# A change to a kernel

A Trainium2 kernel in Tile. Each change is traced through the code before it is run; then its result is given, and at the end why.

## The inputs

From the reference program:

~~~python
D_MODEL = 1024
BATCH = 1
SEQ = 1024
DEPTH = 1
MEM_LEN = 256
EPS = 1e-6
GLA_HEADS = 4
GLA_DK = 64
GLA_DV = 128
GLA_RANK = 16
GLA_TAU = 16.0
GLA_CHUNK = 64
SWA_HEADS = 8
SWA_KV_HEADS = 2
SWA_DH = 64
WINDOW = 128
REL_BUCKETS = 32
REL_MAX_DIST = 128
CROSS_HEADS = 4
CROSS_DH = D_MODEL // CROSS_HEADS
D_FF = 2816
CONV_WIDTH = 3
GLA_KW = GLA_HEADS * GLA_DK
GLA_VW = GLA_HEADS * GLA_DV
SWA_QW = SWA_HEADS * SWA_DH
SWA_KVW = SWA_KV_HEADS * SWA_DH
D_MIX = GLA_VW + SWA_QW
IN_SPLITS = (GLA_KW, GLA_KW, GLA_VW, GLA_VW, GLA_RANK, SWA_QW, SWA_KVW, SWA_KVW)
D_IN = 2320
kernel_name = "hybrid_gla_swa_parallel_heads"
_drawn_inputs = setup_inputs
def setup_inputs(seed: int = 0) -> dict:
    key = jax.random.key(seed)
    ks = jax.random.split(key, 24)
    f32 = jnp.float32
    def nrm(k, shape, scale):
        return jax.random.normal(k, shape, f32) * scale
    def gain(k, shape):
        return 1.0 + 0.02 * jax.random.normal(k, shape, f32)
    return {
        "x": nrm(ks[0], (BATCH, SEQ, D_MODEL), 1.0),
        "mem": nrm(ks[1], (BATCH, MEM_LEN, D_MODEL), 1.0),
        "norm_mix": gain(ks[2], (DEPTH, D_MODEL)),
        "w_in": nrm(ks[3], (DEPTH, D_MODEL, D_IN), D_MODEL ** -0.5),
        "w_alpha": nrm(ks[4], (DEPTH, GLA_RANK, GLA_KW), GLA_RANK ** -0.5),
        "b_alpha": nrm(ks[5], (DEPTH, GLA_KW), 0.1),
        "gla_gain": gain(ks[6], (DEPTH, GLA_DV)),
        "rel_bias": nrm(ks[7], (REL_BUCKETS, SWA_HEADS), 0.5),
        "sinks": nrm(ks[8], (DEPTH, SWA_HEADS), 0.5),
        "w_out": nrm(ks[9], (DEPTH, D_MIX, D_MODEL), D_MIX ** -0.5),
        "norm_cross": gain(ks[10], (DEPTH, D_MODEL)),
        "norm_mem": gain(ks[11], (DEPTH, D_MODEL)),
        "w_q_c": nrm(ks[12], (DEPTH, D_MODEL, D_MODEL), D_MODEL ** -0.5),
        "w_k_c": nrm(ks[13], (DEPTH, D_MODEL, D_MODEL), D_MODEL ** -0.5),
        "w_v_c": nrm(ks[14], (DEPTH, D_MODEL, D_MODEL), D_MODEL ** -0.5),
        "w_o_c": nrm(ks[15], (DEPTH, D_MODEL, D_MODEL), D_MODEL ** -0.5),
        "norm_ffn": gain(ks[16], (DEPTH, D_MODEL)),
        "w_up": nrm(ks[17], (DEPTH, D_MODEL, 2 * D_FF), D_MODEL ** -0.5),
        "conv_w": nrm(ks[18], (DEPTH, CONV_WIDTH, 2 * D_FF), CONV_WIDTH ** -0.5),
        "conv_b": nrm(ks[19], (DEPTH, 2 * D_FF), 0.01),
        "w_down": nrm(ks[20], (DEPTH, D_FF, D_MODEL), D_FF ** -0.5),
        "norm_final": gain(ks[21], (D_MODEL,)),
    }
def setup_inputs(seed=0):
    import zlib
    import numpy as np
    out = dict(_drawn_inputs(seed))
    spreads = {}
    factors = {'norm_mix': 3.032,
     'b_alpha': 2.792,
     'gla_gain': 6.208,
     'sinks': 28.939,
     'norm_cross': 8.0,
     'norm_mem': 8.0,
     'norm_ffn': 12.017,
     'conv_b': 24.029,
     'norm_final': 7.523}
    for name, (base, spread) in spreads.items():
        noise = np.random.default_rng([zlib.crc32(name.encode()), seed]).standard_normal(out[name].shape)
        drawn = base * np.exp(spread * noise) if base else spread * noise
        out[name] = __import__('jax').numpy.asarray(drawn.astype(out[name].dtype))
    for name, factor in factors.items():
        out[name] = (out[name] * factor).astype(out[name].dtype)
    return out
~~~

## The kernel

This version passes the check below. Parts that the changes do not touch are left out, as marked.

~~~python
import itertools
import math
from contextlib import ExitStack, contextmanager
import numpy as np
import concourse.bass as bass
import concourse.tile as tile
from concourse import mybir
from concourse.masks import make_identity
F32 = mybir.dt.float32
F32R = mybir.dt.float32r
BF16 = mybir.dt.bfloat16
I32 = mybir.dt.int32
# ... lines 13 to 15 left out
DRAM = bass.MemoryType.DRAM
P = 128
T = 1024
D = 1024
NT = T // P
NK = D // P
MEM = 256
# ... lines 23 to 26 left out
NREL = 383
# ... lines 28 to 44 left out
class Layer:
    def __init__(self, ctx, tc, a, out):
        self.tc, self.nc, self.a, self.out = tc, tc.nc, a, out
        e = ctx.enter_context
        self.const = e(tc.tile_pool(name="const", bufs=1))
        self.tiny = e(tc.tile_pool(name="tiny", bufs=3))
        self.dram = e(tc.tile_pool(name="dram", bufs=1, space=DRAM))
# ... lines 52 to 56 left out
    def pool(self, name, side="left"):
        with self.tc.tile_pool(name=name, bufs=1, side=side, reuse_waits="tile") as p:
            yield lambda tag, shape=(P, T), dt=F32, bufs=1: p.tile(list(shape), dt, name=self.name(tag), tag=tag,
                                                                  bufs=bufs)
    def wslot(self, s, shape=(P, NK, P)):
        return self.wnew("w", shape, F32R, NW)
    def stage(self, shape=(P, NK, P)):
        return self.wnew("st", shape, F32, 3)
    def small(self, s, shape, dt=F32, bufs=3):
        return self.tiny.tile(list(shape), dt, name=self.name(s), tag=s, bufs=bufs)
# ... lines 67 to 69 left out
    def banks(self, **roles):
        with self.tc.tile_pool(name=self.name("psum"), bufs=1, space=PSUM, reuse_waits="tile") as self.psum:
            self.roles = roles
            yield
    def bank(self, role):
        return self.psum.tile([P, 512], F32, name=self.name("ps" + role), tag=role, bufs=self.roles[role])
    def split(self, src, hi, lo, gain=None):
        nc = self.nc
        if gain is None:
            h = nc.scalar.copy(out=hi, in_=src)
            l = nc.vector.tensor_tensor(out=lo, in0=src, in1=hi.bitcast(F32), op=ALU.subtract)
        else:
            h = nc.scalar.mul(out=hi, in_=src, mul=gain)
            l = nc.vector.scalar_tensor_tensor(out=lo, in0=src, scalar=gain, in1=hi.bitcast(F32),
                                               op0=ALU.mult, op1=ALU.subtract)
        return h, l
    def load(self, pieces, shape=(P, NK, P), alloc=None, parts=1, gains=None):
        st = self.fetch(pieces, shape)
# ... lines 88 to 91 left out
        hi, lo = alloc("wh", shape), alloc("wl", shape)
# ... lines 93 to 96 left out
    def fetch(self, pieces, shape=(P, NK, P)):
        st = self.stage(shape)
        for dst, src in pieces:
# ... lines 100 to 104 left out
    def load_cols(self, w, c0, gains=None):
        return self.load(self.columns(w, c0), gains=gains)
    def mm3(self, out, lh, ll, rh, rl, start, stop):
        mm = self.nc.tensor.matmul
        mm(out, lhsT=lh, rhs=rh, start=start, stop=False)
        mm(out, lhsT=lh, rhs=rl, start=False, stop=False)
        mm(out, lhsT=ll, rhs=rh, start=False, stop=stop)
    def proj_t(self, w, act, evac, order=range(NK), role="F"):
        hi, lo = w
        order = list(order)
        for h in range(2):
            ps = self.bank(role)
            for k in order:
                xh, xl = act(k, h)
                self.mm3(ps, hi[:, k], lo[:, k], xh, xl, k == order[0], k == order[-1])
            evac(slice(512 * h, 512 * h + 512), ps)
# ... lines 121 to 145 left out
    def broadcast_rows(self, cols, bc, halves=(0, 1), role="O"):
# ... lines 147 to 154 left out
        ps = self.bank("O")
# ... lines 156 to 158 left out
        sl = slice(4 * half, 4 * half + 4)
        self.rsqrt(r[:, sl], ps[:, sl], D, 4)
    def rstd_of_sum(self, sq):
        nc = self.nc
        ps = self.bank("O")
        for i in range(NT):
            nc.tensor.matmul(ps[:, i:i + 1], lhsT=sq[:, i * P:(i + 1) * P], rhs=self.ones[:, 0:1],
                             start=True, stop=True)
        r = self.small("rstd", [P, NT])
        self.rsqrt(r, ps[:, :NT], D, NT)
        return r
# ... lines 170 to 175 left out
        self.ident = const.tile([P, P], F32, name="ident")
# ... lines 177 to 189 left out
        at = 0
        for nm, src, n in group:
# ... lines 192 to 194 left out
        ps = self.bank("O")
# ... lines 196 to 210 left out
    def v(self, nm, i=0):
        c = self.col[nm] + i
        return self.vec[:, c:c + 1]
# ... lines 214 to 220 left out
        ps = self.bank("O")
# ... lines 222 to 224 left out
        line = self.dram.tile([8, NREL], F32, name="line")
# ... lines 226 to 231 left out
        src = skew[:, 127:127 + P * (NREL - 1)].rearrange("h (q i) -> q h i", i=NREL - 1)
        self.bias = [new("bias", [P, 4, 256], bufs=2) for _ in range(2)]
# ... lines 234 to 237 left out
        ps = self.bank("O")
# ... lines 239 to 263 left out
        parts = [[new("wg", [P, 3, MEM], F32R, 8) for _ in range(2)] for _ in range(3)]
# ... lines 265 to 278 left out
        k_d = self.k_d = self.dram.tile([4, P, T], F32, name="k_d")
        v_d = self.v_d = self.dram.tile([4, P, T], F32, name="v_d")
        wv = a["w_v_c"][0].rearrange("(kt p) c -> p kt c", p=P)
        weights, banks, keys = {}, [], []
# ... lines 283 to 340 left out
        for k, (hi, lo) in enumerate(self.x):
# ... lines 342 to 361 left out
    def row_tile(self, i, weights, evac, role="F"):
        n, hs, ls = weights
        ps = self.bank(role)
        tk = slice(i * P, (i + 1) * P)
# ... lines 366 to 373 left out
        def evac(i, ps):
            r = self.rstd[:, i:i + 1]
            nc.scalar.mul(out=self.ga[:, i], in_=ps[:, 0:16], mul=r)
            for d, c in ((self.sv, 16), (self.gva, 144)):
                nc.vector.tensor_scalar(out=d[:, i], in0=ps[:, c:c + P], scalar1=r, scalar2=None, op0=ALU.mult)
# ... lines 379 to 394 left out
        st = [load_weights(0, 3), load_weights(3, 6)]
# ... lines 396 to 404 left out
        def transposed(i, k):
            tk = slice(i * P, (i + 1) * P)
            ps = self.bank("S").rearrange("p (k t) -> p k t", k=4)
            for q in range(4):
                nc.tensor.transpose(ps[:, q], xr[i][:, (k + q) * P:(k + q + 1) * P], self.ident)
            self.split(ps, xh[:, k:k + 4, tk], xl[:, k:k + 4, tk])
# ... lines 411 to 419 left out
        with self.tc.manual_schedule(engines={e.PE, e.DVE, e.Activation}):
# ... lines 421 to 448 left out
        def evac(i, ps):
            self.nc.vector.tensor_scalar(out=self.gvb[i // 2][:, i % 2], in0=ps[:, :n],
                                         scalar1=self.rstd[:, i:i + 1], scalar2=None, op0=ALU.mult)
        ps = [self.bank(r) for r in "FFS"]
# ... lines 453 to 470 left out
        for _ in self.cols_parts(t, w, scale):
# ... lines 472 to 474 left out
        hi, lo = w
# ... lines 476 to 487 left out
        first = [self.load_cols(w, 256, self.mix_gains(0, NK))]
# ... lines 489 to 505 left out
        self.sq = []
# ... lines 507 to 519 left out
        nc.scalar.copy(out=wal, in_=wf)
# ... lines 521 to 527 left out
        at = new("prob", [96, T], F32R, 4)
        halves = [slice(0, 512), slice(512, 1024)]
# ... lines 530 to 573 left out
        nc.scalar.copy(out=self.ke[:, g].rearrange("p i c -> p (i c)"), in_=pk)
# ... lines 575 to 623 left out
        with self.tc.manual_schedule(engines={mybir.EngineType.DVE, mybir.EngineType.Activation}):
# ... lines 625 to 697 left out
        ps = [self.bank("S").rearrange("p (q t v) -> p q t v", q=2, t=2) for _ in range(2)]
# ... lines 699 to 706 left out
    def gla_states(self, i, state, ps, new, between=None):
# ... lines 708 to 735 left out
    def gla_products(self, i, states):
        mm = self.nc.tensor.matmul
        po = [self.bank("F").rearrange("p (n v) -> p n v", n=4) for _ in range(2)]
        for q in range(2):
            for t in range(2):
                for p in range(2):
                    first = q == t == 0
                    mm(po[p][:, 2 * q + t], lhsT=self.att2[:, p, 2 * q + t], rhs=self.gla_v(i + q, 2 * t + p),
                       start=first, stop=False, skip_group_check=not first)
        for q in range(2):
            for t in range(2):
                for c, p in ((0, 0), (1, 1), (0, 1), (1, 0)):
                    pr = slice(64 * p, 64 * p + 64)
# ... lines 749 to 752 left out
    def gla_norm(self, po, new, after=None):
        nc = self.nc
        ssq = self.small("gssq", [P, 8])
        for p in range(2):
            sq = new("lse", [P, 512], bufs=2).rearrange("p (n v) -> p n v", n=4)
# ... lines 758 to 771 left out
    def gla_gated(self, i, o, new):
        nc = self.nc
        tk = slice(i * P, (i + 2) * P)
        gated = []
        for u in range(2):
            pt = self.bank("S").rearrange("p (t q) -> p t q", t=2)
# ... lines 778 to 786 left out
    def gla_split(self, i, gated):
        sl = slice((i % 4) * P, (i % 4 + 2) * P)
        for u in range(2):
            hi, lo = self.og[u][i // 4]
            self.split(gated[u], hi[:, :, sl], lo[:, :, sl])
    def swa(self, new, fill):
        nc = self.nc
        self.ow_d = self.dram.tile([2, 2, 2, P, T], F32, name="ow_d")
        with self.tc.manual_schedule(engines={mybir.EngineType.PE}):
            probs, last = self.swa_softmax(0, new)
            for b in range(NT):
                done = probs
                if b < NT - 1:
                    probs, last = self.swa_softmax(b + 1, new)
# ... lines 801 to 809 left out
    def swa_softmax(self, b, new):
# ... lines 811 to 814 left out
        ps = [[self.bank("S").rearrange("p (t k) -> p t k", t=2) for _ in range(2)] for _ in range(2)]
        for u in range(2):
            for t in range(2):
                for g in range(2):
                    pr = slice(64 * g, 64 * g + 64)
                    nc.tensor.matmul(ps[u][g][:, t, :nk], lhsT=self.sq[2 * u + t][pr, q], rhs=self.sk[pr, k0:k0 + nk],
                                     start=True, stop=True)
        probs = []
        for u in range(2):
            prob = new("prob", [P, 4, 256], bufs=4)
            mx = self.small("mx", [P, 4])
# ... lines 826 to 837 left out
            den = self.small("den", [P, 4])
            for n in range(4):
                last = nc.scalar.activation(out=prob[:, n, :nk], in_=prob[:, n, :nk], func=AF.Exp,
                                            bias=nm[:, n:n + 1], accum_out=den[:, n:n + 1])
# ... lines 842 to 850 left out
        return probs, last
    def swa_transposed(self, b, probs, new):
        nc = self.nc
        out = []
        for j in range(self.swa_keys(b)[1] // P):
            for g in range(2):
                pp = self.bank("S").rearrange("p (n q) -> p n q", n=4)
                for u in range(2):
                    for t in range(2):
                        nc.tensor.transpose(pp[:, 2 * u + t], probs[u][:, 2 * g + t, j * P:(j + 1) * P], self.ident)
                pts = new("pts", [P, 512], bufs=9)
                nc.scalar.copy(out=pts, in_=pp.rearrange("p n q -> p (n q)"))
                out.append(pts)
        return out
    def swa_values(self, b, pts, new):
# ... lines 866 to 868 left out
        po = self.bank("O")
        for j in range(nb):
            for g in range(2):
                nc.tensor.matmul(po[64 * g:64 * g + 64], lhsT=self.sv[:, k0 // P + j, 64 * g:64 * g + 64],
                                 rhs=pts[2 * j + g], start=j == 0, stop=j == nb - 1)
        ow = [new("pts", [P, 512], F32R, 9) for _ in range(2)]
        self.split(po, *ow)
        for s, t in enumerate(ow):
            for u in range(2):
                dst = self.ow_d[s, u, b // 4].rearrange("p (t q) -> p t q", t=2)[:, :, (b % 4) * P:(b % 4 + 1) * P]
                src = t[:, 256 * u:256 * u + 256].bitcast(F32).rearrange("p (t q) -> p t q", t=2)
                nc.gpsimd.dma_start(out=dst, in_=src)
    def swa_mix(self):
        for h in range(2):
            for u in range(2):
                hi, lo = (self.xnew("x", [P, 2, 512], F32R, 16) for _ in range(2))
                for t in range(2):
                    self.mix[4 + 2 * u + t, h] = (hi[:, t], lo[:, t])
# ... lines 887 to 940 stand in the diff
                return tuple(hcnew("act0", [P, 2, 512], F32R, 8) for _ in range(2))
            if n == "s3" or (n, q) in (("a22", 0), ("s2", 0)):
# ... lines 943 to 958 stand in the diff
                split("a21", q, x0, t1)
                yield
            for q in (0, 2):
                split("a11", q, x0, t0)
                yield
            split("a12", 0, x1, t0)
            yield
            split("a22", 0, x1, t1)
            yield
            for q in (0, 2):
                sums(q, a21, a11, a21, sub)
                split("s3", q, x0, t1)
                yield
            sums(0, a21, a22, a21, sub)
            sums(0, a22, a21, a11, add)
            yield
            split("s2", 0, x0, t1)
            yield
            sums(0, a12, a12, a21, sub)
            split("s4", 0, x1, t0)
            yield
        def middle():
            split("a12", 2, x1, t0)
            yield
        def late():
            split("a22", 2, x1, t1)
            yield
            sums(2, a21, a22, a21, sub)
            sums(2, a22, a21, a11, add)
            yield
            split("s2", 2, x0, t1)
            sums(2, a12, a12, a21, sub)
            yield
            split("s1", 0, x1, t1)
            split("s1", 2, x1, t1)
            yield
# ... lines 995 to 1073 stand in the diff
        for step in range(2):
            with self.tc.issue_after(marks[0].ins), self.tc.issue_after(marks[1].ins):
                w = next(weights)
            for _ in range(2 if step == 0 else 3):
                next(late, None)
        return w
    def out_weights(self, j, new):
        def room(tag, shape, dt, bufs):
            return new("pt", [P, 2, 512], F32R, 4).rearrange("p a c -> p (a c)").rearrange("p (k c) -> p k c", c=P)
        def halves():
            t = room(None, None, None, None)
            return iter((t[:, 0:4], t[:, 4:8]))
        return self.block_weights(self.a["w_o_c"][0], 2 * j * P, (2 * j + 1) * P, room, halves, j == 1)
    def out_add(self, x, sl, ps, tmp):
        nc = self.nc
        nc.vector.tensor_tensor(out=x, in0=ps, in1=x, op=ALU.add)
        if sl.start not in self.started:
            self.started.append(sl.start)
            nc.scalar.activation(out=self.ss[:, sl], in_=x, func=AF.Square)
        else:
            sq = tmp("sq", [P, 512], bufs=1)
            nc.scalar.activation(out=sq, in_=x, func=AF.Square)
            nc.vector.tensor_tensor(out=self.ss[:, sl], in0=self.ss[:, sl], in1=sq, op=ALU.add)
    def out_tiles(self, o8):
        for _ in range(2):
            self.h2.append(o8("o8", bufs=8))
            self.nc.sync.dma_start(out=self.h2[-1], in_=self.h1_d[len(self.h2) - 1])
# ... lines 1101 to 1107 stand in the diff
                banks[c, h] = self.bank("F")
            (wh, wl), act = w[c], self.wo[f"a{h + 1}{kh + 1}"]
            for q in range(4):
                self.mm3(banks[c, h], wh[:, 4 * kh + q], wl[:, 4 * kh + q], *act[q], kh == q == 0, kh == 1 and q == 3)
# ... lines 1112 to 1118 stand in the diff
        product(1, 1, 1)
        yield
    def out_pair(self, j, weights, h, tmp, role, order, between):
        nc = self.nc
        tt, mm = nc.vector.tensor_tensor, nc.tensor.matmul
        b11, b21, b22, w1, w2, w3, w4 = weights
        left = dict(zip("1234567", (b11, b21, b22, w4, w1, w2, w3)))
        right = dict(zip("1234567", (self.wo[n] for n in ("a11", "a12", "s4", "a22", "s1", "s2", "s3"))))
        banks = [self.bank(role) for _ in range(3)]
        at = dict(zip(order, (0, 1, 0, 2, 0, 2, 0) if j == 1 else (0, 1, 2, 0, 1, 2, 0)))
        t0, t1 = slice(0, 512), slice(512, 1024)
        v1, u2, s5 = (tmp("c", [P, 512], bufs=3) for _ in range(3))
        def product(n):
            ps = banks[at[n]]
            new = n in "1456"
            for q in range(4):
                for i, (l, r) in enumerate(((0, 0), (0, 1), (1, 0))):
                    mm(ps, lhsT=left[n][l][:, q], rhs=right[n][q][r], start=new and q == 0 and i == 0,
                       stop=new and q == 3 and i == 2, skip_group_check=not new)
            return ps
        def out(i, sl, ps, u=None):
            if u is not None:
                tt(out=u, in0=ps, in1=u, op=ALU.add)
                ps = u
            self.out_add(h[i][:, sl], sl, ps, tmp)
        for n in order:
            ps = product(n)
            if n == "1":
                nc.scalar.copy(out=v1, in_=ps)
            elif n == "2":
                out(0, t0, ps)
            elif n == "3":
                out(1, t0, ps, u2)
            elif n == "5":
                nc.scalar.copy(out=s5, in_=ps)
            elif n == "6":
# ... lines 1155 to 1165 left out
        ps = self.bank("T")
# ... lines 1167 to 1170 left out
        nc.scalar.copy(out=t, in_=ps)
        nc.gpsimd.dma_start(out=self.h2_d[4 * half:4 * half + 4, :, tile * P:(tile + 1) * P].rearrange("i p c -> p i c"),
                            in_=t)
    def cross_out(self, new, tmp, o8, weights, bc):
# ... lines 1175 to 1184 left out
        def turn(j, which):
            hi, lo = (new("q", [P, 2, 512], F32R, 8) for _ in range(2)) if which[0] == 0 else u.pop()
# ... lines 1187 to 1212 left out
        for j in range(1, last + 1):
# ... lines 1214 to 1218 left out
            if j == last - 1:
                weights = [weights, self.plain_weights(0)]
                weights, plain = weights
        turn(last, (1,))
        banks = [self.bank("F") for _ in range(2)]
# ... lines 1224 to 1228 left out
        for k in range(NK):
            hi, lo = u[k // 2]
# ... lines 1231 to 1234 left out
    def ffn_norm(self, anew, hcnew, bc):
        self.ab = {}
        for h, kh in ((1, 0), (1, 1), (0, 0), (0, 1)):
            sl = slice(512 * h, 512 * h + 512)
            if (h, kh) == (1, 0):
                parts = [self.act_part(hcnew, 1) for _ in range(2)]
# ... lines 1241 to 1250 left out
    def ffn_sums(self):
        tt = self.nc.vector.tensor_tensor
        t0, t1 = slice(0, 512), slice(512, 1024)
        self.s = [[] for _ in range(4)]
        for q in range(4):
            x0, x1 = self.h2[q], self.h2[4 + q]
# ... lines 1257 to 1262 left out
    def ffn_split_sums(self, hcnew, which):
        for n, half in which:
            parts = [self.act_part(hcnew, half) for _ in range(2)]
# ... lines 1266 to 1271 left out
    def up_plain(self, w, new, us=None):
        done = us is not None
        us = us or [new("uy", bufs=4) for _ in range(2)]
        for h in range(done, 2):
            banks = [self.bank(role) for role in "FS"]
# ... lines 1277 to 1283 left out
        def halves():
            return iter([wnew("w2", [P, 4, P], F32R, 4) for _ in range(2)])
        _, _, weights = self.block_weights(self.a["w_up"][0], j * P, DFF + j * P, wnew, halves)
        return weights
    def block_weights(self, w, cg, cv, wnew, halves, t14_first=False):
        nc = self.nc
        tt = nc.vector.tensor_tensor
        src = w.rearrange("(kt p) c -> p kt c", p=P)
        g, v = self.stage(), self.stage()
        nc.sync.dma_start(out=g, in_=src[:, :, cg:cg + P])
        nc.sync.dma_start(out=v, in_=src[:, :, cv:cv + P])
        def parts(t, slot):
            hi, lo = slot(), slot()
            self.split(t, hi, lo)
            return [(hi[:, c:c + 4], lo[:, c:c + 4]) for c in range(0, t.shape[1], 4)]
        lo4, hi4 = slice(0, 4), slice(4, 8)
        b11, b21 = parts(g, lambda: self.wslot("w"))
        yield
        b22 = halves()
        b22, = parts(v[:, hi4], lambda: next(b22))
        tt(out=g[:, lo4], in0=v[:, lo4], in1=g[:, lo4], op=ALU.subtract)
        tt(out=v[:, lo4], in0=v[:, hi4], in1=v[:, lo4], op=ALU.subtract)
        tt(out=v[:, hi4], in0=v[:, hi4], in1=g[:, lo4], op=ALU.subtract)
        tt(out=g[:, hi4], in0=g[:, hi4], in1=v[:, hi4], op=ALU.subtract)
        if t14_first:
            t1, t4 = parts(g, lambda: self.wslot("w"))
            yield
        t3, t2 = parts(v, lambda: wnew("wx", [P, NK, P], F32R, 2))
        if not t14_first:
            yield
            t1, t4 = parts(g, lambda: self.wslot("w"))
        yield b11, b21, b22, t1, t2, t3, t4
    def up_winograd(self, j, weights, new, xnew):
        nc = self.nc
        tt = nc.vector.tensor_tensor
        b11, b21, b22, t1, t2, t3, t4 = weights
        s1, s2, s3, s4 = self.s
        def product(ps, b, a, first):
            for q in range(4):
                for n, (l, r) in enumerate(((0, 0), (0, 1), (1, 0))):
                    nc.tensor.matmul(ps, lhsT=b[l][:, q], rhs=a[q][r], start=first and q == 0 and n == 0,
                                     stop=first and q == 3 and n == 2, skip_group_check=not first)
        ug, uv = new("uy", bufs=4), new("uy", bufs=4)
        v1, u2, u3 = (xnew("c", [P, 512], bufs=4) for _ in range(3))
        p1, p6, p5 = (self.bank("FS"[j % 2]) for _ in range(3))
        t0, t1s = slice(0, 512), slice(512, 1024)
        product(p1, b11, self.ab[0, 0], True)
        nc.scalar.copy(out=v1, in_=p1)
        product(p6, t2, s2, True)
        tt(out=u2, in0=p6, in1=v1, op=ALU.add)
        product(p1, b21, self.ab[0, 1], False)
        nc.scalar.copy(out=ug[:, t0], in_=p1)
        product(p6, t3, s3, False)
        tt(out=u3, in0=p6, in1=v1, op=ALU.add)
        product(p5, t1, s1, True)
        tt(out=uv[:, t1s], in0=p5, in1=u3, op=ALU.add)
        product(p1, t4, self.ab[1, 1], True)
        tt(out=ug[:, t1s], in0=p1, in1=u3, op=ALU.add)
        product(p5, b22, s4, False)
        tt(out=uv[:, t0], in0=p5, in1=u2, op=ALU.add)
# ... lines 1344 to 1362 left out
        slots = iter([lambda: pre("pre", [P, 2, 512], F32, 6)] * 6 + [lambda: hcnew("act0", [P, 2, 512], F32, 8)] * 8 +
                     [lambda: hcnew("act1", [P, 2, 512], F32, 8)] * 8 +
                     [lambda: self.dnew("res", [P, 2, 512], F32, 17)] * 17)
# ... lines 1366 to 1389 left out
    def ffn_down(self, pre, hcnew):
        nc, n = self.nc, NJ // 2
        tt = nc.vector.tensor_tensor
        sub, add, mult = ALU.subtract, ALU.add, ALU.mult
        a, b, blocks, ends, stream = self.down_loads(pre, hcnew)
        a11, a12, a21, a22 = a[0, 0], a[0, 1], a[1, 0], a[1, 1]
        b11, b12, b21, b22 = b[0, 0], b[0, 1], b[1, 0], b[1, 1]
# ... lines 1397 to 1402 left out
        def operand(src, new=None):
# ... lines 1404 to 1409 left out
        def product(ps, left, right, first, before=(), later=(), ops=(), tail=1, end=None):
# ... lines 1411 to 1461 left out
        def row_factors(t, count, c, part=None):
# ... lines 1463 to 1526 left out
        def s1(k):
# ... lines 1528 to 1532 left out
        late = [half_row(c12[i], c11[i], i, 0) for i in range(4)]
# ... lines 1534 to 1543 left out
        before = [snapshot(x[i], c22[i], 4 + i, 1) for i in range(4)]
# ... lines 1545 to 1551 left out
        def s4(k):
# ... lines 1553 to 1555 left out
        r, steps = row_factors(4, 4, 0)
# ... lines 1557 to 1593 left out
        product(y, s4, lambda k: b22[k], False, [half_row(x[i], c21[i], 4 + i, 0) for i in range(4)], later, tail=4,
                end=end)
    def run(self):
        self.mix = {}
        wstack, psums = ExitStack(), ExitStack()
        self.wnew = wstack.enter_context(self.pool("wpool", "right"))
        xs = ExitStack()
        with xs:
            self.xnew = xs.enter_context(self.pool("xpool", "right"))
            with self.pool("keep") as keep:
                psums.enter_context(self.banks(F=2, S=4, O=2))
                self.constants()
                with self.pool("p1") as new:
# ... lines 1607 to 1610 left out
                    self.vectors(self.vec_rows[7:], new, self.nc.gpsimd)
                    self.swa_bias(new)
                    self.gla_gates(keep, new)
                    self.cols_swa(new)
                    self.save_x(new)
                    self.gate_silu(self.swa(new, self.swa_fill(keep)))
                    first = self.row_weights([(640, 384)], range(4))
                with self.pool("p2") as new, self.tc.manual_schedule(engines={mybir.EngineType.PE}):
                    n, hs, ls = self.row_weights([(640, 384)], range(4, NK), lambda s, sh: new("wg", sh, F32R, 8))
                    rows = self.memory_rows()
                    self.rows_b(new, (n, first[1] + hs, first[2] + ls), self.memory_transposed(rows, new))
                    prepare, multiply = self.memory_parts(new)
                    xs.close()
                    self.xnew = xs.enter_context(self.pool("mix", "right"))
                    self.gla(new, prepare, multiply)
            hcs, o8s = ExitStack(), ExitStack()
            hcs.enter_context(self.pool("shift"))("shift", [P, 304])
# ... lines 1628 to 1641 stand in the diff
                    plain, banks = self.cross_out(new, sqnew, o8, weights, bc)
            pres = ExitStack()
            with self.pool("a", "right") as anew, self.pool("u", "right") as new, ExitStack() as wxs:
                with o8s:
                    with sqs:
                        us = [new("uy", bufs=4) for _ in range(2)]
                        for u, ps in zip(us, banks):
                            self.nc.vector.tensor_tensor(out=u[:, :512], in0=ps, in1=bc[:, :512], op=ALU.mult)
                        self.ffn_norm(anew, hcnew, bc)
                    wnew = wxs.enter_context(self.pool("wx", "right"))
                    us = self.up_plain(plain, new, us)
                    for j in range(1, NPLAIN):
                        weights = self.plain_weights(j)
                        if j == 1:
                            self.ffn_sums()
                        silu = self.ffn_up(j - 1, us, new)
                        us = self.up_plain(weights, new)
                    self.ffn_split_sums(hcnew, ((2, 0), (1, 0)))
                    weights = self.up_weights(NPLAIN, wnew)
                    self.ffn_split_sums(hcnew, ((3, 1), (4, 1)))
                    silu = self.ffn_up(NPLAIN - 1, us, new)
                pre = pres.enter_context(self.pool("pre"))
                with self.pool("xy") as xnew:
                    for j in range(NPLAIN, NJ):
# ... lines 1666 to 1668 left out
                        if j == NJ - 1:
                            down = self.ffn_down(pre, hcnew)
                            next(down)
                        silu = self.ffn_up(j, us, new)
            self.act_set(EXP_LN, silu)
            with wstack, hcs, pres, self.pool("res") as self.dnew:
                list(down)
_INS = ["x", "mem", "norm_mix", "w_in", "w_alpha", "b_alpha", "gla_gain", "rel_bias", "sinks", "w_out",
        "norm_cross", "norm_mem", "w_q_c", "w_k_c", "w_v_c", "w_o_c", "norm_ffn", "w_up", "conv_w", "conv_b",
# ... lines 1678 to 1693 left out
~~~

## The check

Each version is built for the chip and then run in the instruction-level simulator with its race detector on. The run must end, and the outputs must be finite and agree with the reference within bounds. A version can fail by a data race, a semaphore race, a deadlock, NaN or inf, wrong values, a read of memory that it has not written, or a refusal by the build. The simulator fills memory that was never written with NaN and refuses most reads of bytes that still belong to an earlier tile. Tile gives a tile its slot at its first write; tiles of one tag take their slots in the order in which the code first writes them, while other ready work may be reordered; a deadlock over slots is found when the kernel is built. The race detector takes semaphore waits and drains, with what follows from them, as order. Queue order serves between TensorE's matmuls and transposes, except in the row-tile case below; on another engine it does not order a compute instruction's write after an earlier compute instruction's read, whatever the distance. It also counts as data races, when nothing orders them, two engines on one PSUM bank and 32-partition quadrant, reads included; two matmuls from different row tiles of one tiling mode into one bank and quadrant; and two Pool instructions in which different Q7 cores both read or both write the same 16 partitions, the cores being counted from each operand's start partition. A wait on an engine's compute instruction covers its earlier compute instructions. Most reads of SBUF or PSUM bytes last written under another tensor's name are refused, padding included.

## Change 1, to the kernel above

~~~diff
--- before.py
+++ after.py
@@ -887,54 +887,62 @@
                 for s, t in enumerate((hi, lo)):
                     self.nc.sync.dma_start(out=t.bitcast(F32).rearrange("p t q -> p (t q)"), in_=self.ow_d[s, u, h])
                     yield
-    def mix_out(self, new, hcnew):
+    def mix_out(self, new, hcnew, o8):
         nc, a = self.nc, self.a
+        tt = nc.vector.tensor_tensor
+        sub, add = ALU.subtract, ALU.add
+        t0, t1 = slice(0, 512), slice(512, 1024)
         w = a["w_out"][0]
         self.h1_d = self.dram.tile([NK, P, T], F32, name="h1_d")
-        self.hc = []
+        self.xg = [o8("o8", bufs=8) for _ in range(NK)]
+        self.qa = {}
+        parts = {}
         ss = self.bc_tile("ss")
+        def block(n, q, src):
+            if q % 2 == 0:
+                parts[n] = self.act_part(hcnew, 0 if n in ("a11", "a12") else 1)
+            hi, lo = (t[:, q % 2] for t in parts[n])
+            self.split(src, hi, lo)
+            self.qa.setdefault(n, []).append((hi, lo))
         for j in range(NK):
             c = slice(j * P, (j + 1) * P)
             pieces = [(lambda t: t[:, 0:4], w[0:512, c].rearrange("(kt p) c -> p kt c", p=P))]
             for g in range(2):
                 pieces.append((lambda t, g=g: t[64 * g:64 * g + 64, 4:8],
                                w[512 + 256 * g:768 + 256 * g, c].rearrange("(kt p) c -> p kt c", p=64)))
-            if j % 2 == 0:
-                self.hc.append(self.act_pair(hcnew))
             def evac(sl, ps, j=j):
                 res = new("res", [P, 512], bufs=3)
                 nc.gpsimd.dma_start(out=res, in_=self.xt_d[j, :, sl])
-                hi, lo = self.hc[j // 2][sl.start // 512]
-                self.add_residual(ps, res, ss[:, sl], j == 0, hi[:, j % 2], lo[:, j % 2], self.v("norm_cross", j), new)
+                tt(out=res, in0=ps, in1=res, op=add)
+                x, x0, q, late = self.xg[j], self.xg[j % 4], j % 4, j >= 4
+                nc.scalar.mul(out=x[:, sl], in_=res, mul=self.v("norm_cross", j))
+                if sl.start == 0:
+                    block("a12" if late else "a11", q, x[:, t0])
+                elif late:
+                    block("a22", q, x[:, t1])
+                    tt(out=x0[:, t1], in0=x[:, t1], in1=x0[:, t1], op=sub)
+                    tt(out=x[:, t1], in0=x0[:, t1], in1=x0[:, t0], op=add)
+                    tt(out=x[:, t0], in0=x[:, t0], in1=x0[:, t1], op=sub)
+                else:
+                    tt(out=x[:, t1], in0=x[:, t0], in1=x[:, t1], op=sub)
+                    block("s3", q, x[:, t1])
+                if j == 0:
+                    nc.scalar.activation(out=ss[:, sl], in_=res, func=AF.Square)
+                else:
+                    sq = new("sq", [P, 512], bufs=2)
+                    nc.scalar.activation(out=sq, in_=res, func=AF.Square)
+                    tt(out=ss[:, sl], in0=ss[:, sl], in1=sq, op=add)
                 nc.gpsimd.dma_start(out=self.h1_d[j, :, sl], in_=res)
             with self.tc.issue_after(self.turned.ins), self.tc.issue_after(self.scaled.ins):
                 self.proj_t(self.load(pieces), lambda k, h: self.mix[k, h], evac, order=(4, 5, 6, 7, 0, 1, 2, 3),
                             role="FS"[j % 2])
         self.ss_cross = ss
     @staticmethod
-    def act_pair(new):
-        return [Layer.act_part(new, h) for h in range(2)]
-    @staticmethod
     def act_part(new, h):
         return tuple(new(f"act{h}", [P, 2, 512], F32R, 8) for _ in range(2))
-    @staticmethod
-    def paired(acts):
-        return lambda k, h: tuple(t[:, k % 2] for t in acts[k // 2][h])
-    def add_residual(self, ps, res, ss, first, hi, lo, gain, new):
-        nc = self.nc
-        nc.vector.tensor_tensor(out=res, in0=ps, in1=res, op=ALU.add)
-        if hi is not None:
-            self.split(res, hi, lo, gain)
-        if first:
-            nc.scalar.activation(out=ss, in_=res, func=AF.Square)
-        else:
-            sq = new("sq", [P, 512], bufs=2)
-            nc.scalar.activation(out=sq, in_=res, func=AF.Square)
-            nc.vector.tensor_tensor(out=ss, in0=ss, in1=sq, op=ALU.add)
     def out_operands(self, new, hcnew):
         tt = self.nc.vector.tensor_tensor
         t0, t1 = slice(0, 512), slice(512, 1024)
-        x0, x1 = self.oc[:4], self.oc[4:]
         self.wo = {n: [None] * 4 for n in ("a11", "a12", "a21", "a22", "s1", "s2", "s3", "s4")}
         def pair(n, q):
             if n in ("a11", "a12"):
@@ -943,16 +951,17 @@
                 return tuple(hcnew("act1", [P, 2, 512], F32R, 8) for _ in range(2))
             tag, bufs = ("kv", 4) if n == "s4" else ("q", 8)
             return tuple(new(tag, [P, 2, 512], F32R, bufs) for _ in range(2))
-        def split(n, q, tiles, sl):
+        def split(n, q, at, sl):
             hi, lo = pair(n, q)
             for i in range(2):
-                self.split(tiles[q + i][:, sl], hi[:, i], lo[:, i])
+                self.split(self.oc[at + q + i][:, sl], hi[:, i], lo[:, i])
                 self.wo[n][q + i] = (hi[:, i], lo[:, i])
         def sums(q, out, x, y, op):
             for i in (q, q + 1):
                 tt(out=out(i), in0=x(i), in1=y(i), op=op)
-        a11, a21 = (lambda i: x0[i][:, t0]), (lambda i: x0[i][:, t1])
-        a12, a22 = (lambda i: x1[i][:, t0]), (lambda i: x1[i][:, t1])
+        x0, x1 = 0, 4
+        a11, a21 = (lambda i: self.oc[i][:, t0]), (lambda i: self.oc[i][:, t1])
+        a12, a22 = (lambda i: self.oc[4 + i][:, t0]), (lambda i: self.oc[4 + i][:, t1])
         sub, add = ALU.subtract, ALU.add
         def early():
             for q in (0, 2):
@@ -995,79 +1004,197 @@
             split("s4", 2, x1, t0)
             yield
         return early, middle, late
-    def cross(self, new, cpnew, o8, hcnew):
+    def query_sums(self, new):
+        for n, at, sl in (("s2", 0, slice(512, 1024)), ("s1", 4, slice(512, 1024)), ("s4", 4, slice(0, 512))):
+            self.qa[n] = []
+            for q in range(0, 4, 2):
+                hi, lo = (new("sx", [P, 2, 512], F32R, 12) for _ in range(2))
+                for i in range(2):
+                    self.split(self.xg[at + q + i][:, sl], hi[:, i], lo[:, i])
+                    self.qa[n].append((hi[:, i], lo[:, i]))
+    def query_weights(self, h, new):
+        def halves():
+            return iter([new("w2", [P, 4, P], F32R, 4) for _ in range(2)])
+        _, _, weights = self.block_weights(self.a["w_q_c"][0], 2 * h * P, (2 * h + 1) * P, new, halves)
+        return weights
+    def query_pair(self, weights, order, banks, tmp, o8):
+        nc, mm = self.nc, self.nc.tensor.matmul
+        tt, add = nc.vector.tensor_tensor, ALU.add
+        b11, b21, b22, w1, w2, w3, w4 = weights
+        left = dict(zip("1234567", (b11, b21, b22, w4, w1, w2, w3)))
+        right = dict(zip("1234567", (self.qa[n] for n in ("a11", "a12", "s4", "a22", "s1", "s2", "s3"))))
+        out = [[o8("o8", dt=F32R, bufs=8) for _ in range(2)] for _ in range(2)]
+        t0, t1 = slice(0, 512), slice(512, 1024)
+        v1, u2, u3 = (tmp("c", [P, 512], bufs=3) for _ in range(3))
+        ps, first = {}, order == "1276543"
+        def put(d, sl, src):
+            self.split(src, out[d][0][:, sl], out[d][1][:, sl])
+        def summed(d, sl, x, y, to):
+            tt(out=to, in0=x, in1=y, op=add)
+            put(d, sl, to)
+        for n in order:
+            new = n in "1456" or (first and n == "7")
+            if new:
+                ps[n] = self.bank(banks[n])
+            else:
+                ps[n] = ps[{"2": "1", "7": "6", "3": "5"}[n]]
+            for q in range(4):
+                for i, (l, r) in enumerate(((0, 0), (0, 1), (1, 0))):
+                    mm(ps[n], lhsT=left[n][l][:, q], rhs=right[n][q][r], start=new and q == 0 and i == 0,
+                       stop=new and q == 3 and i == 2, skip_group_check=not new)
+            if n == "1":
+                nc.scalar.copy(out=v1, in_=ps[n])
+            elif n == "2":
+                put(0, t0, ps[n])
+            elif n == "6":
+                tt(out=u2, in0=ps[n], in1=v1, op=add)
+                if first:
+                    tt(out=u3, in0=ps["7"], in1=u2, op=add)
+            elif n == "7" and not first:
+                tt(out=u3, in0=ps[n], in1=v1, op=add)
+            elif n == "5":
+                summed(1, t1, ps[n], u3, v1)
+            elif n == "4":
+                summed(0, t1, ps[n], u3, u3)
+            elif n == "3":
+                summed(1, t0, ps[n], u2, u2)
+        return out
+    def cross_scales(self):
+        nc = self.nc
+        self.rs = self.small("rs16", [P, NT], bufs=1)
+        self.nrs = self.small("nrs16", [P, NT], bufs=1)
+        rc = self.rstd_of_sum(self.ss_cross)
+        nc.vector.tensor_scalar(out=self.rs, in0=rc, scalar1=1.0 / 16, scalar2=None, op0=ALU.mult)
+        nc.vector.tensor_scalar(out=self.nrs, in0=rc, scalar1=-1.0 / 16, scalar2=None, op0=ALU.mult)
+    def memory_load(self, src, t):
+        self.nc.sync.dma_start(out=t.bitcast(F32).rearrange("p s d m -> p (s d m)"), in_=src)
+        return t
+    def scores(self, q, kt, g):
+        ps = self.bank("S").rearrange("p (i k) -> p i k", i=2)
+        for i in range(2):
+            tk = slice((2 * g + i) * P, (2 * g + i + 1) * P)
+            for d in range(2):
+                self.mm3(ps[:, i], q[d][0][:, tk], q[d][1][:, tk], kt[:, 0, d], kt[:, 1, d], d == 0, d == 1)
+        return ps
+    def softmax(self, ps, g, cpnew):
+        nc = self.nc
+        mx = self.small("cmx", [P, 2])
+        nc.vector.tensor_reduce(out=mx, in_=ps, axis=mybir.AxisListType.X, op=ALU.max)
+        nc.vector.tensor_tensor(out=mx, in0=mx, in1=self.nrs[:, 2 * g:2 * g + 2], op=ALU.mult)
+        pr = cpnew("cp", [P, 2, MEM], bufs=3)
+        den = self.small("cden", [P, 2])
+        for i in range(2):
+            nc.scalar.activation(out=pr[:, i], in_=ps[:, i], func=AF.Exp, bias=mx[:, i:i + 1],
+                                 scale=self.rs[:, 2 * g + i:2 * g + i + 1], accum_out=den[:, i:i + 1])
+        nc.vector.reciprocal(out=den, in_=den)
+        for i in range(2):
+            nc.vector.tensor_scalar(out=pr[:, i], in0=pr[:, i], scalar1=den[:, i:i + 1], scalar2=None, op0=ALU.mult)
+        return pr
+    def queries(self, new, tmp, cpnew, kt, o8):
+        nc = self.nc
+        q_d = self.dram.tile([2, 2, 2, P, T], F32, name="q_d")
+        weights = self.query_weights(2, new)
+        self.query_sums(new)
+        q = {}
+        for n, h in enumerate((2, 3, 0, 1)):
+            order = "1276543" if n == 0 else "1627543"
+            banks = dict(zip("14567", "FFSFF" if n == 0 else "SSSS" if n == 1 else "FFFF"))
+            ready = weights
+            q[h] = self.query_pair(ready, order, banks, tmp, o8)
+            if n < 3:
+                weights = self.query_weights((2, 3, 0, 1)[n + 1], new)
+            if n == 0:
+                self.cross_scales()
+            if h > 1:
+                for d in range(2):
+                    for s in range(2):
+                        nc.gpsimd.dma_start(out=q_d[h - 2, d, s], in_=q[h][d][s].bitcast(F32))
+            if h == 0:
+                probs = {(0, g): self.softmax(self.scores(q[0], kt, g), g, cpnew) for g in range(3)}
+        return q, q_d, probs
+    def cross(self, new, cpnew, o8, hcnew, q, q_d, probs, kt):
         nc, a = self.nc, self.a
-        rs = self.small("rs16", [P, NT], bufs=1)
-        nrs = self.small("nrs16", [P, NT], bufs=1)
         self.oc = []
-        act = self.paired(self.hc)
-        for h in range(4):
-            q = [(new("q", dt=F32R, bufs=8), new("q", dt=F32R, bufs=8)) for _ in range(2)]
-            kt = new("kv", [P, 2, 2, MEM], F32R, 4)
-            vm = new("kv", [P, 2, 2, MEM], F32R, 4)
-            nc.sync.dma_start(out=kt.bitcast(F32).rearrange("p s d m -> p (s d m)"), in_=self.k_d[h])
-            nc.sync.dma_start(out=vm.bitcast(F32).rearrange("p s d m -> p (s d m)"), in_=self.v_d[h])
+        kts, vms, parts = {0: kt}, {}, {}
+        def keys(h):
+            kts[h] = self.memory_load(self.k_d[h], new("kv", [P, 2, 2, MEM], F32R, 4))
+        def memory_values(h):
+            vms[h] = self.memory_load(self.v_d[h], new("kv", [P, 2, 2, MEM], F32R, 4))
+        def reload(h):
+            q[h] = [[new("q", dt=F32R, bufs=8) for _ in range(2)] for _ in range(2)]
             for d in range(2):
-                def evac(sl, ps, d=d):
-                    self.split(ps, q[d][0][:, sl], q[d][1][:, sl])
-                self.proj_t(self.load_cols(a["w_q_c"][0], (2 * h + d) * P), act, evac)
-                if h == d == 0:
-                    rc = self.rstd_of_sum(self.ss_cross)
-                    nc.vector.tensor_scalar(out=rs, in0=rc, scalar1=1.0 / 16, scalar2=None, op0=ALU.mult)
-                    nc.vector.tensor_scalar(out=nrs, in0=rc, scalar1=-1.0 / 16, scalar2=None, op0=ALU.mult)
-            oc = [o8("o8", bufs=8) for _ in range(2)]
-            side = iter(())
-            if h == 3:
-                self.oc += oc
+                for s in range(2):
+                    nc.sync.dma_start(out=q[h][d][s].bitcast(F32), in_=q_d[h - 2, d, s])
+        def transposed(h, g):
+            if g % 2 == 0:
+                parts[h, g // 2] = [new("pt", [P, 2, 512], F32R, 4) for _ in range(2)]
+            pt = self.bank("T").rearrange("p (k q) -> p k q", k=2)
+            pr = probs.pop((h, g))
+            for k in range(2):
+                for i in range(2):
+                    nc.tensor.transpose(pt[:, k, i * P:(i + 1) * P], pr[:, i, k * P:(k + 1) * P], self.ident)
+            sl = slice(256 * (g % 2), 256 * (g % 2) + 256)
+            return self.split(pt, *(t[:, :, sl] for t in parts[h, g // 2]))
+        def values(h, n, role):
+            if n == 0:
+                self.oc += [o8("o8", bufs=8) for _ in range(2)]
+            pth, ptl = parts.pop((h, n))
+            for d in range(2):
+                ps = self.bank(role)
+                c = slice(P * d, P * d + P)
+                for k in range(2):
+                    self.mm3(ps, vms[h][:, 0, k, c], vms[h][:, 1, k, c], pth[:, k], ptl[:, k], k == 0, k == 1)
+                nc.scalar.copy(out=self.oc[2 * h + d][:, 512 * n:512 * n + 512], in_=ps)
+        def steps(side, count):
+            for _ in range(count):
+                next(side, None)
+        keys(1)
+        memory_values(0)
+        reload(2)
+        memory_values(1)
+        keys(2)
+        reload(3)
+        for h in range(3):
+            if h == 2:
                 early, middle, late = self.out_operands(new, hcnew)
-                side = early()
-            for n in range(2):
-                pth, ptl = new("pt", [P, 2, 512], F32R, 4), new("pt", [P, 2, 512], F32R, 4)
-                if h == 3 and n == 0:
-                    plain = [self.load_cols(a["w_o_c"][0], c * P) for c in range(2)]
-                elif h == 3:
-                    weights = self.out_weights(1, new)
-                    next(weights)
-                    side = itertools.chain(middle(), side)
-                for g in range(2 * n, 2 * n + 2):
-                    ps = self.bank("S").rearrange("p (i k) -> p i k", i=2)
-                    for i in range(2):
-                        tk = slice((2 * g + i) * P, (2 * g + i + 1) * P)
-                        for d in range(2):
-                            self.mm3(ps[:, i], q[d][0][:, tk], q[d][1][:, tk], kt[:, 0, d], kt[:, 1, d],
-                                     d == 0, d == 1)
-                    mx = self.small("cmx", [P, 2])
-                    nc.vector.tensor_reduce(out=mx, in_=ps, axis=mybir.AxisListType.X, op=ALU.max)
-                    nc.vector.tensor_tensor(out=mx, in0=mx, in1=nrs[:, 2 * g:2 * g + 2], op=ALU.mult)
-                    pr = cpnew("cp", [P, 2, MEM], bufs=3)
-                    den = self.small("cden", [P, 2])
-                    for i in range(2):
-                        nc.scalar.activation(out=pr[:, i], in_=ps[:, i], func=AF.Exp, bias=mx[:, i:i + 1],
-                                             scale=rs[:, 2 * g + i:2 * g + i + 1], accum_out=den[:, i:i + 1])
-                    nc.vector.reciprocal(out=den, in_=den)
-                    for i in range(2):
-                        nc.vector.tensor_scalar(out=pr[:, i], in0=pr[:, i], scalar1=den[:, i:i + 1], scalar2=None,
-                                                op0=ALU.mult)
-                    pt = self.bank("T").rearrange("p (k q) -> p k q", k=2)
-                    for k in range(2):
-                        for i in range(2):
-                            nc.tensor.transpose(pt[:, k, i * P:(i + 1) * P], pr[:, i, k * P:(k + 1) * P], self.ident)
-                    sl = slice(256 * (g % 2), 256 * (g % 2) + 256)
-                    marks = self.split(pt, pth[:, :, sl], ptl[:, :, sl])
-                    for _ in range(4):
-                        next(side, None)
-                for d in range(2):
-                    ps = self.bank("O")
-                    c = slice(P * d, P * d + P)
-                    for k in range(2):
-                        self.mm3(ps, vm[:, 0, k, c], vm[:, 1, k, c], pth[:, k], ptl[:, k], k == 0, k == 1)
-                    nc.scalar.copy(out=oc[d][:, 512 * n:512 * n + 512], in_=ps)
-            if h < 3:
-                self.oc += oc
-        for _ in side:
+                early = early()
+                plain = [self.load_cols(a["w_o_c"][0], c * P) for c in range(2)]
+            for g in range(4):
+                transposed(h, g)
+                if h == g == 0:
+                    probs[0, 3] = self.softmax(self.scores(q[0], kts[0], 3), 3, cpnew)
+                score = self.scores(q[h + 1], kts[h + 1], g)
+                if g == 0 and h:
+                    values(h - 1, 1, "F")
+                    memory_values(h + 1)
+                    if h == 1:
+                        keys(3)
+                if g == 2:
+                    values(h, 0, "F")
+                probs[h + 1, g] = self.softmax(score, g, cpnew)
+                if h == 2 and g:
+                    steps(early, 1)
+        first = self.out_first(plain, o8, lambda tag, shape, bufs: cpnew("cp", shape, bufs=3))
+        transposed(3, 0)
+        values(2, 1, "F")
+        steps(early, 2)
+        next(first)
+        transposed(3, 1)
+        steps(early, 2)
+        next(first)
+        values(3, 0, "S")
+        transposed(3, 2)
+        weights = self.out_weights(1, new)
+        next(weights)
+        steps(early, 4)
+        next(first)
+        marks = transposed(3, 3)
+        for _ in early:
             pass
+        for _ in middle():
+            pass
+        values(3, 1, "S")
         late = late()
-        first = self.out_first(plain, o8, lambda tag, shape, bufs: cpnew("cp", shape, bufs=3))
         next(first)
         next(late)
         next(first)
@@ -1101,7 +1228,6 @@
     def out_first(self, w, o8, tmp):
         self.h2, self.started = [], []
         self.ss = self.bc_tile("ss")
-        self.out_tiles(o8)
         banks = {}
         def product(c, h, kh):
             if kh == 0:
@@ -1112,7 +1238,11 @@
             if kh == 1:
                 sl = slice(512 * h, 512 * h + 512)
                 self.out_add(self.h2[c][:, sl], sl, banks[c, h], tmp)
-        for key in ((0, 0, 0), (1, 0, 0), (0, 1, 0), (0, 0, 1), (1, 1, 0), (1, 0, 1)):
+        for key in ((0, 0, 0), (1, 0, 0), (0, 1, 0)):
+            product(*key)
+            yield
+        self.out_tiles(o8)
+        for key in ((0, 0, 1), (1, 1, 0), (1, 0, 1)):
             product(*key)
         yield
         product(0, 1, 1)
@@ -1628,14 +1758,21 @@
             hcnew = hcs.enter_context(self.pool("hc"))
             o8 = o8s.enter_context(self.pool("o8"))
             with self.pool("p3") as new:
-                self.mix_out(new, hcnew)
+                self.mix_out(new, hcnew, o8)
         self.g_d = self.dram.tile([NJ, P, T], F32, name="g_d")
         psums.close()
         with self.banks(F=3, S=3, T=1, O=1):
             sqs = ExitStack()
+            heads = ExitStack()
+            with self.tc.manual_schedule(engines={mybir.EngineType.PE}):
+                kvnew = heads.enter_context(self.pool("kv0"))
+                cpnew = heads.enter_context(self.pool("cp"))
+                kt = self.memory_load(self.k_d[0], kvnew("kt", [P, 2, 2, MEM], F32R))
+                with self.pool("cq") as tmp, self.pool("pq", "right") as new:
+                    queries = self.queries(new, tmp, cpnew, kt, o8)
             with self.pool("p4", "right") as new:
-                with self.pool("cp") as cpnew:
-                    weights = self.cross(new, cpnew, o8, hcnew)
+                with heads, self.tc.manual_schedule(engines={mybir.EngineType.PE}):
+                    weights = self.cross(new, cpnew, o8, hcnew, *queries, kt)
                 sqnew = sqs.enter_context(self.pool("sq"))
                 bc = sqnew("bc")
                 with self.tc.manual_schedule(engines={mybir.EngineType.PE}):
~~~

### Trace

1. Hunks in order.
- `mix_out`: eight `o8` tiles `xg`; blocks a11/a12 (`act0`) and s3/a22 (`act1`); sums in place; `act_pair`, `paired`, `add_residual` go.
- `out_operands`: `self.oc` is indexed late.
- New `query_sums` (`sx`, 12), `query_weights`, `query_pair` (`o8`, `c`, roles F/S), `cross_scales`, `scores`, `softmax` and `queries` (`q_d` in DRAM).
- `cross`: pipelined over heads, with tags `kv`, `q`, `pt`, `cp`, `o8`.
- `out_first`: three more yields, and `out_tiles` moves later.
- `run`: pools `kv0`, `cp`, `cq`, `pq`, and TensorE in manual order.

2. Is the algebra in `mix_out` right? Write A11, A21 for k-tiles 0–3 in the two token halves and A12, A22 for 4–7. Trip j=0 half 1 gives x[t1] = A11−A21 = S3. Trip j=4 half 1 gives x0[t1] = A22−S3 = S2, x[t1] = S2+A11 = A21+A22 = S1, and x[t0] = A12−S2 = S4. `query_sums` reads s2 at (0,t1), s1 at (4,t1) and s4 at (4,t0). These match, and a22 is split before x[t1] is overwritten.

3. Weights: `block_weights` forms g.lo = B12−B11 = T1, v.lo = B22−B12 = T3, v.hi = B22−T1 = T2 and g.hi = B21−T2 = −T4. With `t14_first` false it yields three times, as `_, _, weights` wants. In order "1276543": P1+P2 goes to (0,t0); u2=P6+P1; u3=P7+u2; P5+u3 goes to (1,t1); P4' + u3 goes to (0,t1), the sign being in T4; P5+P3+u2 goes to (1,t0). All four blocks of both heads' halves are Winograd's. In "1627543" P7 accumulates onto P6 after u2 read it, and u3 = P6+P7+P1. The same.

4. Do the banks suffice? Pair 0 takes F for 1, 7, 6, S for 5, then F for 4: a fourth F, reusing bank 1, whose last read is `put(0, t0, ps["2"])`, earlier in code. Pair 1 takes S for 1, 6, 5, 4, likewise. The `start` flags are set on the first matmul of each new group in its own bank; the Trainium skill's PSUM page says a matmul without `first_mm` adds where the bit is set, which holds for 2, 3 and, in order "1627543", 7. Every VectorE sum has one PSUM input, since u2, u3 and v1 are SBUF.

5. `o8` slots. `xg` takes 8, released by the splits of `query_sums` and the earlier block reads. Outputs come in order head 2 (4 tiles), head 3 (4), head 0, head 1. Head 0 needs head 2's slots, freed by the four stores to `q_d`; head 1 needs head 3's. Then oc0–3 need head 0, last read by `self.scores(q[0], kts[0], 3)` in trip h=g=0, while `values(0, 0)` comes at g=2. oc4–7 need head 1, last read in trip h=0, g=3; the first use is at h=2, g=2. No cycle.

6. Can `cp` with three slots deadlock? Let i=4h+g. Trip i does transposed(i), scores(i+4), softmax(i+4). At i=0 slots hold 0, 1, 2; transposed(0) frees one for 3; softmax(4) needs transposed(1), which is later in code. TensorE is the only engine held to code order, and its next steps are scores(4), already placed, then transposed(1), which needs only probs 1 and the T bank. That bank needs the split of transposed(0), free to run ahead on ACT and DVE. So softmax(4) waits but TensorE does not wait on it. In general scores(i+4) needs the S bank from softmax(i+1), whose slot needs transposed(i−2), earlier. In the last trip i=11, softmax(15) needs transposed(12), which `transposed(3, 0)` supplies after probs 12 was made. It closes by that order.

7. `kv`: k1, v0, v1, k2 fill four slots. At h=1, g=0 v2 takes k1 (finished in h=0) and k3 takes v0, after `values(0, 1)`. At h=2, g=0 v3 takes k2 (finished in h=1).

8. `pt`: parts (h,0) and (h,1) make four. Parts (h+1,0) reuse (h,0), freed by `values(h, 0)` at g=2. `out_weights` takes `pt` only past its first yield, after all four are read. `q`: head 2's reloaded tiles give way to a21 at h=2, g=1 and g=2; head 3's are read up to h=2, g=3, and a22's second half is written only in `late`.

9. Does each `early` step find its heads written? Step 1 (a21 of oc0, oc1, t1) is at h=2, g=1; `values(0,1)` ran at h=1, g=0. Step 2 is at g=2; `values(1,1)` ran at h=2, g=0. Step 5 (a12, oc4) follows `values(2,0)`; step 6 (a22) follows `values(2,1)`. `first` trips 1–3 need a11 (steps 3, 4) and a21 (1, 2). Trip 4 needs a12's second half from `middle`, after `values(3, 0)`; `product(0, 1, 1)` follows the first `late` step. `out_tiles` in trip 4 takes oc0 and oc1 slots, whose last reads are in `early`, by then drained.

10. F banks: `out_first` holds three F for trips 1–3, and meanwhile head 3's values use "S". The last F user before is `values(2, 1, "F")`, evacuated by a scalar copy. The fourth F in trip 4 reuses banks[0,0], evacuated just before.

11. New names: `q_d` is fully written per [h−2,d,s] before the reload, a DRAM tile that is tracked. `kt` is loaded from `k_d`, made earlier. `rs` and `nrs` are set after pair 0 and used after head 0. `cp` tiles of shape [P,512] have the same 2 KiB.

12. Space. During `queries`: hc 64, o8 32, kv0 4, cp 6, cq 6, pq 8+8+48=64, together 176 KiB besides the small `shift` pool, constants and weights. The passing cross-out phase holds hc 64, o8 32, p4 64 and at least 12 of `sq`, 172 KiB. NW and the constant pool are in left-out lines, so the total cannot be formed; the growth is at most a few KiB.

13. Removed helpers `paired` and `act_pair`: the printed callers are all gone; unseen lines are not judged. Winograd rounding enters sharp softmax scores, but each product keeps the three-term split, so the errors stay small.

14. No fault follows from the printed lines. The riskiest access is the exp write of softmax(i+4) into a `cp` slot freed by a later transpose; TensorE's order with `transposed(h, g)` closes it. The remaining doubt is space. A pass is expected.

Verdict before the run: it passes the check (chance of passing: 77 in 100).

### Result

The version passed the check. It also gave the right result on a Trainium2 chip.

## Why change 1 passed

A near version deadlocked:

~~~text
DeadlockException: Deadlock detected!
Tile st1039_5970 (needed by I-5972, InstDMACopy from kernel.py::1424) is waiting for a slot of tag 'st' of pool 'wpool' (bufs=3); all of that tag's slots are held by st1038_5969, st980_5605, st981_5606.
Tile psS847_4978 (needed by I-4979, InstMatmult from kernel.py::109) is waiting for a slot of tag 'S' of pool 'psum719' (bufs=3); all of that tag's slots are held by psS815_4779, psS816_4792, psS817_4805.
Tile kv887_5179 (needed by I-5180, InstDMACopy from kernel.py::1070) is waiting for a slot of tag 'kv' of pool 'p4' (bufs=4); all of that tag's slots are held by kv829_4935, kv830_4937, kv835_4947, kv836_4949.
[cut]
~~~

From that version to this one:

~~~diff
--- before.py
+++ after.py
@@ -1111,10 +1111,10 @@
                         nc.gpsimd.dma_start(out=q_d[h - 2, d, s], in_=q[h][d][s].bitcast(F32))
             if h == 0:
-                ps = [self.scores(q[0], kt, g) for g in range(4)]
-        return q, q_d, ps
-    def cross(self, new, cpnew, o8, hcnew, q, q_d, kt, ps):
+                probs = {(0, g): self.softmax(self.scores(q[0], kt, g), g, cpnew) for g in range(3)}
+        return q, q_d, probs
+    def cross(self, new, cpnew, o8, hcnew, q, q_d, probs, kt):
         nc, a = self.nc, self.a
         self.oc = []
-        kts, vms, probs, parts = {0: kt}, {}, {}, {}
+        kts, vms, parts = {0: kt}, {}, {}
         def keys(h):
             kts[h] = self.memory_load(self.k_d[h], new("kv", [P, 2, 2, MEM], F32R, 4))
@@ -1161,7 +1161,7 @@
                 plain = [self.load_cols(a["w_o_c"][0], c * P) for c in range(2)]
             for g in range(4):
-                if h == 0:
-                    probs[0, g] = self.softmax(ps[g], g, cpnew)
                 transposed(h, g)
+                if h == g == 0:
+                    probs[0, 3] = self.softmax(self.scores(q[0], kts[0], 3), 3, cpnew)
                 score = self.scores(q[h + 1], kts[h + 1], g)
                 if g == 0 and h:
@@ -1773,5 +1773,5 @@
             with self.pool("p4", "right") as new:
                 with heads, self.tc.manual_schedule(engines={mybir.EngineType.PE}):
-                    weights = self.cross(new, cpnew, o8, hcnew, *queries[:2], kt, queries[2])
+                    weights = self.cross(new, cpnew, o8, hcnew, *queries, kt)
                 sqnew = sqs.enter_context(self.pool("sq"))
                 bc = sqnew("bc")
~~~

The riskiest place is the S banks (`banks(F=3, S=3, T=1, O=1)`) held between `scores` and `softmax`, whose `cp` tiles must be first written in code order while TensorE keeps code order.

The near version issued all four head 0 scores in `queries`, and put `self.softmax(ps[g], g, cpnew)` in each h=0 trip of `cross`. So the `cp` order there was (0,0), (1,0), (0,1). Probs (1,0) need `scores(q[1], kts[1], 0)`, which needs an S bank. Probs (0,1), which would free a bank, come after (1,0) in that order. The message shows it: `psS847_4978` waits while psS815, psS816 and psS817 hold all three slots. These are likely head 0 scores 1 to 3, with score 0 already released, and psS847 likely the first head 1 score. The `kv` and `st` waits likely follow from that.

In the passing version softmaxes 0 to 2 run in `queries`. The line `probs[0, 3] = self.softmax(self.scores(q[0], kts[0], 3), 3, cpnew)` stands after `transposed(0, 0)` and before the first head 1 score. S order and `cp` order then agree: the softmax that frees a bank always precedes the score that reuses it. The rule is Tile's first-write order per tag; the message, which is cut, shows the S wait but prints no `cp` line, so the `cp` half is read from the code.

The trace in hindsight. Step 6 decided it: "scores(i+4) needs the S bank from softmax(i+1), whose slot needs transposed(i−2), earlier". Recounted with three S and three `cp` slots, that holds from i=2 on; at i=0 and i=1 softmax(i+1) is one of the first three and takes a slot that no earlier probs hold. Step 14 names the `cp` slot and TensorE's order with `transposed(h, g)`; the S-bank half of the chain, which step 6 also traced, is what the near version broke, by putting softmax (0,1) behind softmax (1,0) in the `cp` order. Step 12 left space open because NW and the constant pool are in left-out lines, and step 13 judged rounding without a calculation; the passing check settles both for the build and the simulator, and the chip run gave the right result.

To carry over. When a pipelining change hoists the scores of one head ahead of their softmaxes, with TensorE held to code order, list the first-write order of the output tag beside that of the PSUM tag. The softmax that frees a bank must not stand behind, in its own tag, one that needs the bank.
